# A change to a kernel

A Trainium2 kernel in raw Bass. Each change is traced through the code before it is run; then its result is given, and at the end why.

## The inputs

From the reference program:

~~~python
D_MODEL = 1024
BATCH = 1
SEQ = 1024
DEPTH = 2
CTX_LEN = 256
GRID_W = 64
D_MIX = D_MODEL
N_GROUPS = 4
GROUP_W = D_MIX // N_GROUPS
HEAD_DIM = 64
GROUP_HEADS = GROUP_W // HEAD_DIM
NORM_EPS = 1e-6
CONV_W = GROUP_W
MLA_HEADS = GROUP_HEADS
MLA_NOPE = HEAD_DIM
MLA_ROPE = HEAD_DIM // 2
MLA_QK = MLA_NOPE + MLA_ROPE
MLA_V = HEAD_DIM
MLA_W = MLA_HEADS * MLA_V
KV_RANK = D_MODEL // 8
ROPE_BASE = 10000.0
Q_BLOCK = 128
RWKV_HEADS = GROUP_HEADS
RWKV_N = HEAD_DIM
RWKV_W = GROUP_W
DECAY_LORA = 64
ICLR_LORA = 64
GATE_LORA = 128
RWKV_GN_EPS = 64e-5
RET_HEADS = GROUP_HEADS
RET_DK = HEAD_DIM
RET_DV = HEAD_DIM
RET_W = GROUP_W
RET_CHUNK = 128
RET_THETA_BASE = 10000.0
N_EXP = 16
CAP_FACTOR = 2
EXP_FF = D_MODEL
COLS_CONV = 3 * CONV_W
COLS_MLA = MLA_HEADS * MLA_QK + KV_RANK + MLA_ROPE
COLS_RWKV = 3 * RWKV_W + DECAY_LORA + ICLR_LORA + GATE_LORA
COLS_RET = 4 * RET_W
IN_COLS = COLS_CONV + COLS_MLA + COLS_RWKV + COLS_RET
~~~

The reference program's inputs, by name, type and shape:

~~~text
x: float32 [1, 1024, 1024]
c: float32 [1, 1024]
ctx: float32 [1, 256, 1024]
c_ctx: float32 [1024]
w_ada: float32 [2, 1024, 6144]
b_ada: float32 [2, 6144]
g_norm1: float32 [2, 1024]
g_norm2: float32 [2, 1024]
w_in: float32 [2, 1024, 3360]
w_out: float32 [2, 1024, 1024]
conv_w: float32 [2, 3, 256]
g_out_conv: float32 [2, 256]
g_kv_norm: float32 [2, 128]
w_uk: float32 [2, 128, 256]
w_uv: float32 [2, 128, 256]
g_q_norm: float32 [2, 96]
g_k_norm: float32 [2, 96]
g_out_mla: float32 [2, 256]
rwkv_mu: float32 [2, 1024]
rwkv_w0: float32 [2, 2, 256]
rwkv_w2: float32 [2, 2, 64, 256]
rwkv_a0: float32 [2, 2, 256]
rwkv_a2: float32 [2, 2, 64, 256]
rwkv_g2: float32 [2, 128, 256]
rwkv_k_k: float32 [2, 256]
rwkv_k_a: float32 [2, 256]
rwkv_r_k: float32 [2, 256]
g_ln_x: float32 [2, 256]
g_ret_norm: float32 [2, 256]
w_router: float32 [2, 1024, 16]
b_router: float32 [2, 16]
w_gate: float32 [2, 16, 1024, 1024]
w_up: float32 [2, 16, 1024, 1024]
w_down: float32 [2, 16, 1024, 1024]
~~~

## The kernel

This version passes the check below. Parts that the changes do not touch are left out, as marked.

~~~python
from contextlib import ExitStack
import numpy as np
import concourse.bass as bass
from concourse import mybir
ALU = mybir.AluOpType
ACT = mybir.ActivationFunctionType
F32 = mybir.dt.float32
I32 = mybir.dt.int32
U32 = mybir.dt.uint32
AX_X = mybir.AxisListType.X
P = 128
D = 1024
KT = D // P
CTX, SEQ = 256, 1024
T = CTX + SEQ
NT = T // P
NCT = CTX // P
# ... lines 18 to 20 left out
GW = 256
HD = 64
H = 4
QK = 96
C_MLA, C_RWKV, C_RET = 768, 1312, 2336
W_MLA, W_RET = 544, 1024
NE, FF = 16, 1024
CAPX, CAPC = 2 * SEQ // NE, 2 * CTX // NE
CH = 64
LEVELS = 6
DB = 16
TOP = (4, 5)
LWC = -float(np.exp(-0.5))
# ... lines 34 to 40 left out
    def up(self, n=1):
        self.made += n
        return self.sem, n
    def at(self, k):
        return self.sem, self.base + k
# ... lines 46 to 64 left out
def linker(eng, sig):
    def link(ins):
        ins.then_inc(*sig.up())
        eng.wait_ge(sig.sem, sig.made)
    return link
def constants():
    f = np.float32
    i = np.arange(P)
# ... lines 73 to 79 stand in the diff
        nlev[:, 0, s] = -((b % 2 == 1) & (a == b - 1)).astype(f)
        nlev[:, 1, s] = -((a % 2 == 1) & (b == a - 1)).astype(f)
    spread = np.zeros((P, DB, P), f)
    for n in range(DB):
        spread[:, n] = (i[:, None] % DB == n) & (i[:, None] // DB == i[None, :] // DB)
# ... lines 85 to 87 left out
    dmask = (i[:, None] % CH // DB == j[None, :] // DB).astype(f)
# ... lines 89 to 106 left out
    reset = np.ones((P, T), f)
# ... lines 108 to 123 left out
    out = dict(sel=np.tile(np.eye(32, dtype=f), (4, 1)), ident=np.eye(P, dtype=f), flip=np.ascontiguousarray(np.eye(P, dtype=f)[::-1]), ones=np.ones((P, P), f), blk=blk, masks=masks.reshape(P, -1),
               nlev=nlev.reshape(P, -1), spread=spread.reshape(P, -1), dsel=dsel, dmask=dmask, reset=reset, dmat=dmat.reshape(P, -1), xi=xi.reshape(P, -1),
               zeta=zeta.reshape(P, -1), gdec=gdec, rope_m=rm.reshape(SEQ, -1), rope_r=rr.reshape(SEQ, -1))
    return {k: np.ascontiguousarray(v.astype(f)) for k, v in out.items()}
class Bufs:
    def __init__(self, nc, ctx, stage):
        self.nc, self.ctx, self.stage = nc, ctx, stage
    def __call__(self, name, shape, dt=F32):
        return self.ctx.enter_context(self.nc.sbuf_tensor(f"{self.stage}_{name}", shape, dt))
# ... lines 133 to 138 left out
MOD_LOADS = KT
class ModRows:
    def __init__(self, nc, g, I, sb, blocks, bank, ring):
        self.nc, self.g, self.I, self.blocks, self.bank, self.ring = nc, g, I, blocks, bank, ring
# ... lines 143 to 146 left out
        sg = g.sg
        self.w_in, self.b_in = [sg(f"mod_in{i}") for i in range(ring)], [sg(f"mod_bias_in{b}") for b in range(len(blocks))]
        self.summed, self.used, self.ready, self.stored = sg("mod_mm"), sg("mod_used"), sg("mod_ready"), sg("stored")
    def load_bias(self, sp, b):
        l, c0 = self.blocks[b]
# ... lines 152 to 154 left out
    def load(self, sp, j):
        l, c0 = self.blocks[j // MOD_LOADS]
# ... lines 157 to 174 left out
    def store(self, sp, b):
        l, c0 = self.blocks[b]
        sp.wait_ge(*self.used.at(b + 1))
        for q in range(4):
            sp.dma_start(self.g.mod[l, :, c0 + 512 * q:c0 + 512 * q + 512], self.rows[32 * q:32 * q + 2, b]).then_inc(*self.stored.up(16))
# ... lines 180 to 184 left out
def stage_project(nc, g, I, l, M, need_ctx):
    sg, ps, hT, yT = g.sg, g.ps, g.hT, g.yT
# ... lines 187 to 197 left out
    for n, (c0, wd, kind, o) in enumerate(groups):
# ... lines 199 to 205 left out
    units = [x[1:] for x in items if x[0] == "unit"]
# ... lines 207 to 213 left out
    A_, B_, C_, D_ = range(4)
    P1, P2, P6, P5, P7, P4, P3 = range(1, 8)
    C11, C22, C21, C12 = range(1, 5)
    T1, T2, T3, T4 = range(1, 5)
    S1, S2, S3, S4 = range(1, 5)
    with ExitStack() as cx:
        sb = Bufs(nc, cx, f"p{l}")
        w = [first_weights(g), sb("w", [P, KT, 512])]
        S = sb("S", [P, 3, 4, SEQ // 2])
        TW = sb("T", [P, 4, 4, 256])
# ... lines 224 to 565 left out
    sg, ps, hT = g.sg, g.ps, g.hT
    QT, KTr, V = S["QT"], S["KT"], S["V"]
    w = mla_weights(g)
    HALF = W_MLA // 2
    LAT = slice(384, 512)
    with ExitStack() as cx:
        sb = Bufs(nc, cx, f"m{l}")
# ... lines 573 to 602 left out
        G = sb("G", [P, 2, KT])
# ... lines 604 to 727 left out
                def x_out(t):
                    act.wait_ge(*xtr.at(2 * t + 1))
                    if t == 0:
                        act.wait_ge(*xcd.at(n_coef))
                    s = 1 if t < NCT else 0
                    for k in range(4):
                        ins = nc.scalar.activation(hT[:, k, t * P:(t + 1) * P], ps[:, XB, k * P:(k + 1) * P],
                                                   ACT.Identity, bias=mc[:, s, 0, k:k + 1], scale=G[:, s, k:k + 1])
                    ins.then_inc(*xea.up())
# ... lines 737 to 829 left out
                def x_out(t):
                    dve.wait_ge(*xtr.at(2 * t + 2))
                    s = 1 if t < NCT else 0
                    for k in range(4, 8):
                        ins = nc.vector.tensor_scalar(hT[:, k, t * P:(t + 1) * P], ps[:, XB, (k - 4) * P:(k - 3) * P],
                                                      G[:, s, k:k + 1], mc[:, s, 0, k:k + 1], ALU.mult, ALU.add)
                    ins.then_inc(*xed.up())
# ... lines 837 to 977 left out
    sg, ps, yT = g.sg, g.ps, g.yT
# ... lines 979 to 981 left out
    units = [(t, h, NCT if t < NCT else NT) for t in qtiles for h in range(H)]
# ... lines 983 to 998 left out
        sb = Bufs(nc, cx, f"a{l}")
# ... lines 1000 to 1031 left out
                def turn(u, i):
                    n = place[u, i]
                    if i == 0:
                        pe.wait_ge(*ex.at(u + 1))
                    if n:
                        turned_out(pe, n - 1)
                    k0, nk = turn_groups(u)[i]
                    for k in range(nk):
                        ins = nc.tensor.transpose(ps[:, TB, k * P:(k + 1) * P], pr[:, u % NP, (k0 + k) * P:(k0 + k + 1) * P], g.ident)
                    ins.then_inc(*tg.up())
                def values(k):
                    turned_out(pe, place[2 * k + 1, len(turn_groups(2 * k + 1)) - 1])
                    if k:
                        pe.wait_ge(*ote.at(k))
                        pe.wait_ge(*od.at(k))
                    if k >= 3:
                        pe.wait_ge(*ye.at((k - 1) // 2))
                    nk = units[2 * k][2]
                    for kt in range(nk):
                        for h in range(2):
                            ins = nc.tensor.matmul(ps[HD * h:HD * h + HD, OB, 0:P], V[:, kt, units[2 * k + h][1]], pt[:, k % 2, h, kt],
                                                   start=(kt == 0), stop=(kt == nk - 1))
                    ins.then_inc(*pv.up())
# ... lines 1055 to 1142 left out
def stage_retention(nc, g, I, l, R_rwkv, need_ctx):
    sg, ps, yT = g.sg, g.ps, g.yT
    t_first = 0 if need_ctx else NCT
    with ExitStack() as cx:
        sb = Bufs(nc, cx, f"r{l}")
# ... lines 1148 to 1156 left out
        G = sb("G", [P, NT, GW])
# ... lines 1158 to 1173 left out
        with nc.Block() as block:
# ... lines 1175 to 1279 left out
            def _(pe):
# ... lines 1281 to 1288 left out
                def sums(t):
# ... lines 1290 to 1294 left out
                    for d in range(2):
                        for h in range(H):
                            hp, c = slice(HD * (h % 2), HD * (h % 2) + HD), h // 2 * P + HD * (h % 2)
# ... lines 1298 to 1306 left out
        sg.settle(stage_over=False)
# ... lines 1308 to 1313 left out
        with nc.Block() as block:
# ... lines 1315 to 1318 left out
            def _(pe):
                def scores(n):
                    ts = slice(tiles[n] * P, (tiles[n] + 1) * P)
                    if n >= 2:
                        pe.wait_ge(*ptd.at(n - 1))
                    for h in range(H):
                        hp = slice(HD * (h % 2), HD * (h % 2) + HD)
# ... lines 1326 to 1329 left out
                def outputs(n):
                    t, b = tiles[n], OB[n % 2]
                    ts = slice(t * P, (t + 1) * P)
# ... lines 1333 to 1343 left out
                def turned(n):
# ... lines 1345 to 1361 left out
            def _(dve):
# ... lines 1363 to 1375 left out
                def gated(n):
# ... lines 1377 to 1382 left out
                    nc.vector.tensor_tensor(on_, on_, G[:, tiles[n]], ALU.mult).then_inc(*od.up())
# ... lines 1384 to 1394 left out
            def _(pool):
                def state(n):
# ... lines 1397 to 1401 left out
                    nc.gpsimd.tensor_tensor(new, old, gd[:].unsqueeze(2).broadcast_to([P, 2, P]), ALU.mult).then_inc(*decayed.up())
# ... lines 1403 to 1414 left out
            def _(act):
                def put_out(n):
                    t = tiles[n]
                    act.wait_ge(*ytr.at(n + 1))
                    for i in range(2):
                        ins = nc.scalar.activation(yT[:, 6 + i, t * P:(t + 1) * P], ps[:, TB[n % 2], i * P:(i + 1) * P], ACT.Copy,
                                                   scale=gr[:, i:i + 1])
# ... lines 1422 to 1436 left out
def stage_rwkv_prep(nc, g, I, l, R, p):
    sg, ps, M = g.sg, g.ps, R["M"]
    A, G, E, KK, KS = *(R[n] for n in ("A", "G", "E", "KK")), R["KS"][p]
# ... lines 1440 to 1443 left out
    KR, BK, ET, tiny = R["KR"], R["BK"], R["ET"], R["tiny"]
    TD, dsel = R["TD"], R["dsel"]
# ... lines 1446 to 1448 left out
    bkd, dm, cd, rm, ru, rs = ([sg(f"rw_{n}{d}") for d in range(2)] for n in ("bkd", "dmm", "cmp", "spr", "rmul", "rsub"))
    def step(d, n):
        j = n if d == 0 else DB - 1 - n
        return j, slice(j + 1, DB) if d == 0 else slice(0, j)
    sqd, wm, am, ssm, acted, gxd, gd, exd, chain = (sg(n) for n in ("sq_done", "rw_wm", "rw_am", "rw_ssm", "evac_a", "rw_gx",
# ... lines 1454 to 1462 stand in the diff
            sp.dma_start(R["reset"][:], g.C["reset"]).then_inc(*small.up(16))
# ... lines 1464 to 1470 stand in the diff
            sp.wait_ge(*masks_in.at(64 if p == 0 else 16))
            sp.wait_ge(*small.at(32))
        @block.tensor
        def _(pe):
            def product(b, lhsT, rhs, spans):
# ... lines 1476 to 1493 stand in the diff
            cx, xx = SPANS[:1], SPANS[1:]
            product(0, *decay[0], cx)
            product(1, *decay[0], xx).then_inc(*wm.up())
# ... lines 1497 to 1507 left out
            product(0, g.blk, KK, cx).then_inc(*ssm.up())
            pe.wait_ge(*lnd.at(1))
            for d in range(2):
                pe.wait_ge(*bkd[d].at(1))
                for n in range(NB):
                    h, t = n % 2, n // 2
                    hp = slice(HD * h, HD * h + HD)
                    for c in range(4):
# ... lines 1516 to 1525 stand in the diff
                    if n == 0:
                        pe.wait_ge(*cd[d].at(1))
                    if n >= 2:
# ... lines 1529 to 1536 stand in the diff
                for (t0, tw, _), b in zip(allv, banks):
                    ins = nc.scalar.activation(dst[:, t0:t0 + tw], bank(ps, b, tw), ACT.Sigmoid, bias=bias)
                ins.then_inc(*acted.up())
            def affine(d, n):
                act.wait_ge(*acted.at(n))
                nc.scalar.activation(E[d][:], A[d][:], ACT.Identity, bias=R["oka"][:, p:p + 1], scale=R["ka"][:, p:p + 1]).then_inc(*kad.up())
            act.wait_ge(*wm.at(1))
            sigmoid(SG[0], (0, 1), R["w0"][:, 0, p:p + 1])
            nc.scalar.activation(KK[:], k, ACT.Square, scale=R["kk"][:, p:p + 1]).then_inc(*sqd.up())
# ... lines 1546 to 1558 left out
            nc.scalar.activation(KS[:], KS[:], ACT.Exp, scale=-0.5).then_inc(*g.rq.up())
            for d in range(2):
                act.wait_ge(*gxd.at(d + 1))
# ... lines 1562 to 1575 stand in the diff
            dve.wait_ge(*small.at(32))
            for d in range(2):
                nc.vector.tensor_copy(TD[:, d], dsel[:, 0:DB].unsqueeze(1).broadcast_to([P, NB, DB]))
            for d in range(2):
                dve.wait_ge(*acted.at(2 * d + 1))
                scan = nc.vector.tensor_tensor_scan(G[d][:], R["reset"][:], SG[d][:], 0.0, ALU.mult, ALU.add)
# ... lines 1582 to 1587 left out
                if d == 0:
                    nc.vector.tensor_tensor(GX[d][:], G[d][:], SG[d][:], ALU.subtract).then_inc(*gxd.up())
                else:
# ... lines 1591 to 1594 left out
                    nc.vector.tensor_tensor(G[d][:], GX[d][:], SG[d][:], ALU.add).then_inc(*gd.up())
            for d in range(2):
                dve.wait_ge(*kad.at(d + 1))
                nc.vector.tensor_tensor(E[d][:], E[d][:], k, ALU.mult).then_inc(*ed.up())
            dve.wait_ge(*g.rq.at(1))
            nc.vector.scalar_tensor_tensor(KK[:], k, R["kk"][:, p:p + 1], KS[:], ALU.mult, ALU.mult).then_inc(*kkd.up())
            dve.wait_ge(*kkd.at(1))
            dve.wait_ge(*ed.at(2))
            for d in range(2):
                nc.vector.tensor_tensor(A[d][:], A[d][:], KK[:], ALU.mult).then_inc(*akd.up())
# ... lines 1605 to 1613 stand in the diff
                for c, b in enumerate(DBANKS[d]):
                    a = slice(c * NT, c * NT + NT)
                    blocks = ps[:, b, 0:32 * NT].rearrange("p (b u n) -> p b u n", u=2, n=DB)
                    link(nc.vector.tensor_scalar(AD[:, d, a], blocks[:, :, 0], dsel[:, DB:DB + 1], None, ALU.mult))
                    ins = nc.vector.scalar_tensor_tensor(AD[:, d, a], blocks[:, :, 1], dsel[:, DB + 1:DB + 2], AD[:, d, a], ALU.mult, ALU.add)
# ... lines 1619 to 1621 left out
            for n in range(DB - 1):
                for d in range(2):
# ... lines 1624 to 1628 left out
                    nc.vector.tensor_tensor(TP[:, d, :, cols], ps[:, RING[d][n % 2], 0:NB * w].rearrange("p (b n) -> p b n", b=NB),
                                            TD[:, d, :, j:j + 1].broadcast_to([P, NB, w]), ALU.mult).then_inc(*ru[d].up())
                for d in range(2):
                    j, cols = step(d, n)
                    dve.wait_ge(*ru[d].at(n + 1))
# ... lines 1634 to 1639 stand in the diff
    sg.settle()
def stage_rwkv_scan(nc, g, I, l, R, p, need_ctx):
    sg, ps, M, yT = g.sg, g.ps, R["M"], g.yT
    KR, BK, ET, TD, BT = R["KR"], R["BK"], R["ET"], R["TD"], R["BYTOK"]
    order = [list(range(NT)), [1, 0] + list(range(NT - 1, NCT - 1, -1))]
    chunks = [[0, 1], [1, 0]]
    DD = (0, 1)
# ... lines 1647 to 1655 stand in the diff
        S = [sb(f"S{d}", [P, 3, CH]) for d in DD]
        LV, CA, YB = [0, 4], [2, 6], [3, 7]
# ... lines 1658 to 1664 stand in the diff
        def has_y(d, s):
            return need_ctx or order[d][s] >= NCT
        def n_y(d, s):
            return sum(has_y(d, u) for u in range(s))
# ... lines 1669 to 1677 stand in the diff
                def carry_r(d, s, q):
                    n, c = 2 * s + q, chunks[d][q]
                    if q == 0:
# ... lines 1681 to 1687 stand in the diff
                                               start=False, stop=True, skip_group_check=True)
                    ins.then_inc(*rm[d].up())
# ... lines 1690 to 1699 stand in the diff
                            pe.wait_ge(*ye[d].at(n_y(d, s)))
                        elif q == 1:
                            pe.wait_ge(*ym[d].at(2 * n_y(d, s) + 1))
                        for h in range(2):
                            nc.tensor.matmul(ps[HALF[h], YB[d], HALF[c]], S[d][HALF[h], n % 3], KE[d][HALF[h], s % 2, 1, HALF[c]],
                                             start=True, stop=False, skip_group_check=True)
                def carry_s(d, s, q):
                    n, c = 2 * s + q, chunks[d][q]
                    pe.wait_ge(*ue[d].at(n + 1))
                    for h in range(2):
                        ins = nc.tensor.matmul(ps[HALF[h], CA[d], Pc], keys(d, s, c, h), values(d, s, c, h), start=True, stop=True)
# ... lines 1711 to 1723 stand in the diff
                        for h in range(2):
# ... lines 1725 to 1738 stand in the diff
                    pe.wait_ge(*xe[d].at(s * NLV + v + 1))
# ... lines 1740 to 1786 stand in the diff
                    n, c = 2 * s + q, chunks[d][q]
                    k = 2 * order[d][s] + c
                    dve.wait_ge(*smm[d].at(n + 1))
                    nc.vector.scalar_tensor_tensor(S[d][:, (n + 1) % 3], S[d][:, n % 3], ET[d][:, 1, k:k + 1], ps[:, CA[d], Pc],
                                                   ALU.mult, ALU.add).then_inc(*su[d].up())
                def y_out(d, s):
                    if has_y(d, s):
# ... lines 1794 to 1796 left out
                        o = ps[:, YB[d], 0:P]
                        if s < order[1 - d].index(t):
                            nc.vector.tensor_copy(y, o).then_inc(*ye[d].up())
# ... lines 1800 to 1829 stand in the diff
                            carry_s(d, s - 1, 0)
                    for d in DD:
# ... lines 1832 to 1841 stand in the diff
            @block.gpsimd
# ... lines 1843 to 1861 stand in the diff
                            pool.wait_ge(*smm[d].at(2 * (s - 1)))
                        for a in range(2):
                            ins = nc.gpsimd.tensor_tensor(KE[d][:, s % 2, a].rearrange("p (c n) -> p c n", c=2),
                                                          KR[d][:, a, t * P:(t + 1) * P].rearrange("p (c n) -> p c n", c=2),
# ... lines 1866 to 1870 left out
            def _(act):
                def r_out(d, s, q):
                    n = 2 * s + q
                    act.wait_ge(*rm[d].at(n + 1))
                    nc.scalar.activation(RR[d][:], ps[:, CA[d], Rc], ACT.Copy, scale=-1.0).then_inc(*re[d].up())
                def u_out(d, s, q):
                    n, c = 2 * s + q, chunks[d][q]
                    act.wait_ge(*umm[d].at(n + 1))
# ... lines 1879 to 1881 left out
                def x_out(d, s, v):
                    act.wait_ge(*xm[d].at(s * NLV + v + 1))
                    nc.scalar.copy(X[d][:].rearrange("p u n -> p (u n)"), ps[:, LV[d], 0:P]).then_inc(*xe[d].up())
                for s in range(NT + 1):
                    inv, car = s < NT, s > 0
# ... lines 1887 to 1892 left out
                    for d in DD:
                        if inv:
                            x_out(d, s, 0)
                    for d in DD:
# ... lines 1897 to 1906 stand in the diff
    sp.dma_start(g.M[:, k, 0:D], I["w_out"][l, k * P:(k + 1) * P]).then_inc(*done.up(16))
# ... lines 1908 to 1914 stand in the diff
    with ExitStack() as cx:
        sb = Bufs(nc, cx, f"ro{l}")
        br = sb("br", [P, 2, P])
# ... lines 1918 to 1920 left out
        with nc.Block() as block:
# ... lines 1922 to 1948 left out
            def _(act):
                for p in range(2):
                    act.wait_ge(*ycd.at(p + 1))
                    nc.scalar.activation(SQ[p][:, al], YC[p][:, al], ACT.Square).then_inc(*sqd.up())
# ... lines 1953 to 1958 left out
                for p in range(2):
                    act.wait_ge(*lnd.at(p + 1))
                    nc.scalar.activation(RS[p][:, al], RS[p][:, al], ACT.Exp, scale=-0.5).then_inc(*g.rq.up())
# ... lines 1962 to 1990 left out
def affinity_rows(g, t):
    p0, c0 = (64, t) if t < NCT else (32 * ((t - NCT) // 4), (t - NCT) % 4)
    return g.aff[p0:p0 + NE, c0 * P:(c0 + 1) * P]
def stage_out(nc, g, I, l, need_ctx):
    sg, ps, yT, M = g.sg, g.ps, g.yT, g.M
    pairs = [(t, t + 1) for t in range(0 if need_ctx else NCT, NT, 2)]
    N = len(pairs)
    order = [t for a, b in pairs for t in (b, a)]
    A_, B_, C_, D_ = 0, 1, 2, 3
# ... lines 2000 to 2002 left out
    with ExitStack() as cx:
        sb = Bufs(nc, cx, f"o{l}")
# ... lines 2005 to 2008 left out
        br = sb("br", [P, NE])
# ... lines 2010 to 2022 left out
        T1, T2, T4 = (ws[:, i] for i in range(3))
# ... lines 2024 to 2044 left out
        lm, lte, sm, lgd, exd, afd, at, ae = sg("ro_lm"), sg("ro_lte"), sg("ro_sm"), sg("ro_lg"), sg("ro_ex"), sg("ro_aff"), sg("ro_at"), sg("ro_ae")
# ... lines 2046 to 2050 left out
        with nc.Block() as block:
            @block.sync
            def _(sp):
                for m in range(2):
                    sp.dma_start(xi_[:, m], g.x_rows(I, l, order[m])).then_inc(*x_in[m].up(16))
# ... lines 2056 to 2343 left out
    src = I[{"g": "w_gate", "u": "w_up", "d": "w_down"}[name[0]]][l, e].rearrange("(k p) f -> p k f", p=P)
# ... lines 2345 to 2348 left out
def stage_topk(nc, g, I, l, need_ctx):
    sg, ps = g.sg, g.ps
    HALF = SEQ // 2
    NP = 64 + NE if need_ctx else 32 + NE
    A, B, C = slice(0, NE), slice(32, 32 + NE), slice(64, 64 + NE)
    t0 = float(CTX if need_ctx else 0)
    with ExitStack() as cx:
        sb = Bufs(nc, cx, f"k{l}")
# ... lines 2357 to 2420 left out
def stage_moe(nc, g, I, l, need_ctx):
    sg, ps = g.sg, g.ps
    RW, w = MOE_RW, g.moe_w
    A_, B_, C_, D_, CB, CD, YB = 0, 1, 2, 3, 4, 5, 6
# ... lines 2425 to 2428 left out
    with ExitStack() as cx:
        sb = Bufs(nc, cx, f"e{l}")
# ... lines 2431 to 2470 left out
        with nc.Block() as block:
# ... lines 2472 to 2722 left out
            def _(dve):
# ... lines 2724 to 2743 left out
                def weight_sums(e, i):
# ... lines 2745 to 2748 left out
                    for q, m in enumerate("gu"):
# ... lines 2750 to 2760 left out
                        to, a, b = ((b11, b12, b11), (t2[:, q], b22, b11), (b12, b22, b12), (b21, t2[:, q], b21))[i]
                        nc.vector.tensor_tensor(to, a, b, ALU.subtract).then_inc(*td.up())
# ... lines 2763 to 2784 left out
                for e in range(NE):
# ... lines 2786 to 2798 left out
                    nc.vector.scalar_tensor_tensor(ye[:], bank(ps, YB, D), g.gate[:, 0, e:e + 1], rows[:], ALU.mult, ALU.mult).then_inc(*yd.up())
# ... lines 2800 to 2814 left out
def build(nc, I, C, out, dbg=None):
# ... lines 2816 to 2818 left out
    def dram(name, shape):
        if dbg is not None and name in dbg:
            return nc.dram_tensor("out_dbg_" + name, shape, F32, kind="ExternalOutput").ap()
        return nc.dram_tensor(name, shape, F32, kind=kind).ap()
# ... lines 2823 to 2826 left out
    g.C, g.out = C, out
# ... lines 2828 to 2835 left out
    with ExitStack() as ctx:
        g.sg = Signals(ctx, nc)
        fixed = Bufs(nc, ctx, "all")
        g.ps = ctx.enter_context(nc.psum_tensor("ps", [P, 8, 512], F32))
        tabs = fixed("tabs", [P, 3, P])
        g.ident, g.ones, g.blk = tabs[:, 0], tabs[:, 1], tabs[:, 2]
# ... lines 2842 to 2852 left out
        with nc.Block() as block:
# ... lines 2854 to 2858 left out
            def _(sp):
                for n, name in enumerate(("ident", "ones", "blk")):
                    sp.dma_start(tabs[:, n], C[name]).then_inc(*small.up(16))
                sp.dma_start(g.sel[:], C["sel"]).then_inc(*small.up(16))
                sp.wait_ge(*small.at(64))
        g.sg.settle()
        for l in range(DEPTH):
            need_ctx = l < DEPTH - 1
            with ExitStack() as lay:
                g.yT = lay.enter_context(nc.sbuf_tensor(f"yT{l}", [P, KT, T], F32))
                M = g.M = lay.enter_context(nc.sbuf_tensor(f"M{l}", [P, 8, T], F32))
                with ExitStack() as mix:
                    with ExitStack() as norm:
# ... lines 2872 to 2877 left out
                        stage_project(nc, g, I, l, M, need_ctx)
                    sb = Bufs(nc, mix, f"rw{l}")
                    R = dict(M=M, w0=sb("w0", [P, 2, 2]), a0=sb("a0", [P, 2, 2]), wa2=sb("wa2", [P, 2, GW]),
                             kk=sb("kk", [P, 2]), ka=sb("ka", [P, 2]), oka=sb("oka", [P, 2]), rk=sb("rk", [P, 2]), gln=sb("gln", [P, 2]),
# ... lines 2882 to 2896 stand in the diff
                                R["dsel"] = ob("dsel", [P, DB + 2])
                                R.update((n, ob(n, [P, 2, T])) for n in ("SG", "GX"))
# ... lines 2899 to 2902 left out
            with nc.sbuf_tensor(f"moe_w{l}", [P, MOE_RW, 4, 512], F32) as g.moe_w:
# ... lines 2904 to 2908 left out
def kernel(**inputs):
# ... lines 2910 to 2914 left out
    arrays, I, C = {}, {}, {}
# ... lines 2916 to 2918 left out
        I[name] = nc.dram_tensor(f"in_{name}_dram", a.shape, _mybir.dt.from_np(a.dtype), kind="ExternalInput").ap()
    for name, a in constants().items():
        arrays[f"const_{name}_dram"] = a
        C[name] = nc.dram_tensor(f"const_{name}_dram", a.shape, _mybir.dt.from_np(a.dtype), kind="ExternalInput").ap()
# ... lines 2923 to 2926 left out
~~~

## The check

Each version is built for the chip and then run in the instruction-level simulator with its race detector on. The run must end, and the outputs must be finite and agree with the reference within bounds. A version can fail by a data race, a semaphore race, a deadlock, NaN or inf, wrong values, a read of memory that it has not written, or a refusal by the build. The simulator fills memory that was never written with NaN and refuses most reads of bytes that still belong to an earlier tile. The race detector takes semaphore waits and drains, with what follows from them, as order. Queue order serves between TensorE's matmuls and transposes, except in the row-tile case below; on another engine it does not order a compute instruction's write after an earlier compute instruction's read, whatever the distance. It also counts as data races, when nothing orders them, two engines on one PSUM bank and 32-partition quadrant, reads included; two matmuls from different row tiles of one tiling mode into one bank and quadrant; and two Pool instructions in which different Q7 cores both read or both write the same 16 partitions, the cores being counted from each operand's start partition. A wait on an engine's compute instruction covers its earlier compute instructions. Most reads of SBUF or PSUM bytes last written under another tensor's name are refused, padding included.

## Change 1, to the kernel above

~~~diff
--- before.py
+++ after.py
@@ -73,7 +73,7 @@
     j = np.arange(CH)
     strict, incl = i[:, None] % CH < j[None, :], i[:, None] % CH <= j[None, :]
     after, from_ = i[:, None] % CH > j[None, :], i[:, None] % CH >= j[None, :]
-    masks = np.stack([np.stack([strict, strict, incl, incl], 1), np.stack([after, after, from_, from_], 1)], 1).astype(f)
+    masks = np.stack([np.stack([strict, incl, incl], 1), np.stack([after, from_, from_], 1)], 1).astype(f)
     nlev = np.zeros((P, 2, len(TOP), CH), f)
     for s, v in enumerate(TOP):
         a, b = i[:, None] % CH // (1 << v), j[None, :] // (1 << v)
@@ -1454,9 +1454,12 @@
                                                                     "rw_g", "rw_ex", "dve_chain"))
     ed, kkd, kad, akd, masks_in = sg("rw_e"), sg("rw_kk"), sg("rw_ka"), sg("rw_ak"), sg("rw_masks_in")
     allv, lnd, small = views(True), sg("ln_done"), sg("small_in")
-    turned, tok_out, ksd = sg("transposed"), sg("rw_tok"), sg("rw_ks")
-    BT, TBANKS = R["BYTOK"], (6, 3, 7, 4)
-    units = [(d, t) for t in range(NT) for d in range(2)]
+    turned, tok_all, tok_out, ksd = sg("transposed"), sg("rw_tok_all"), sg("rw_tok"), sg("rw_ks")
+    padded = sg("rw_padded")
+    BT, TBANKS = R["BYTOK"], ((3, 4), (6, 7))
+    HALF = [slice(0, CH), slice(CH, P)]
+    def chunked(a):
+        return a[:].rearrange("p (c n) -> p c n", n=CH)
     with nc.Block() as block:
         @block.sync
         def _(sp):
@@ -1464,7 +1467,7 @@
             sp.dma_start(dsel[:], g.C["dsel"]).then_inc(*small.up(16))
             if p == 0:
                 sp.dma_start(R["dmask"][:], g.C["dmask"]).then_inc(*masks_in.up(16))
-                sp.dma_start(R["masks"][:], g.C["masks"].rearrange("p (d a n) -> p d a n", d=2, a=4)).then_inc(*masks_in.up(16))
+                sp.dma_start(R["masks"][:], g.C["masks"].rearrange("p (d a n) -> p d a n", d=2, a=3)).then_inc(*masks_in.up(16))
                 sp.dma_start(R["nlev"][:], g.C["nlev"].rearrange("p (d a n) -> p d a n", d=2, a=len(TOP))).then_inc(*masks_in.up(16))
             sp.wait_ge(*gd.at(2))
             sp.dma_start(spread, g.C["spread"].rearrange("p (j n) -> p j n", j=DB)).then_inc(*masks_in.up(16))
@@ -1476,18 +1479,21 @@
                 for s, (t0, tw) in enumerate(spans):
                     ins = nc.tensor.matmul(ps[:, b + s, 0:tw], lhsT, rhs[:, t0:t0 + tw], start=True, stop=True)
                 return ins
-            def by_token(u):
-                d, t = units[u]
-                if u >= 4:
-                    pe.wait_ge(*tok_out.at(u - 3))
-                b = TBANKS[u % 4]
+            def by_token(t):
+                if t >= 2:
+                    pe.wait_ge(*tok_out.at(t - 1))
+                b = TBANKS[t % 2]
+                def turn(h, to, src, at):
+                    return nc.tensor.transpose(ps[:, b[h], to * CH:to * CH + CH], src[HALF[h], at * CH:at * CH + P], g.ident[HALF[h], HALF[h]])
+                for d in range(2):
+                    for c in range(2):
+                        turn(0, 3 * d + 1 + c, R["BKp"][d], 4 * t + 2 * c + 2)
+                        turn(1, 3 * d + 1 + c, R["BKp"][d], 4 * t + 2 * c + 1)
                 for c in range(2):
-                    own = slice(t * P + CH * c, t * P + CH * c + CH)
-                    for src, r, slot in ((BK[d][:, 0], 1, c), (BK[d][:, 1], 0, c), (M[:, 4 + p], 0, 2 + c)):
-                        for h in range(2):
-                            r0, c0 = CH * (1 - h if r else h), slot * P + CH * h
-                            ins = nc.tensor.matmul(ps[r0:r0 + CH, b, c0:c0 + CH], src[:, own], g.ident[:, CH * h:CH * h + CH], start=True, stop=True)
-                ins.then_inc(*turned.up())
+                    turn(0, 6 + c, M[:, 4 + p:7 + p].rearrange("p a n -> p (a n)"), 2 * t + c)
+                    turn(1, 6 + c, M[:, 3 + p:6 + p].rearrange("p a n -> p (a n)"), 2 * NT + 2 * t + c - 1)
+                turn(0, 0, R["BKp"][0], 4 * t)
+                turn(0, 3, R["BKp"][1], 4 * t).then_inc(*turned.up())
             pp = slice(p * P, (p + 1) * P)
             decay = [(R["wa2"][0:64, d, pp], M[0:64, 6]) for d in range(2)]
             rate = [(R["wa2"][64:128, d, pp], M[64:128, 6]) for d in range(2)]
@@ -1516,10 +1522,11 @@
                         cs = slice(t * P + 32 * c, t * P + 32 * c + 32)
                         r0 = CH * (1 - h) + 32 * (c % 2)
                         ins = nc.tensor.matmul(ps[r0:r0 + 32, DBANKS[d][c // 2], 32 * t:32 * t + 32],
-                                               BK[d][hp, 0, cs], KR[d][hp, 0, cs], start=True, stop=True)
+                                               BK[d][hp, 2 * t + c // 2, 0, 32 * (c % 2):32 * (c % 2) + 32], KR[d][hp, 0, cs], start=True, stop=True)
                 ins.then_inc(*dm[d].up())
             pe.wait_ge(*masks_in.at(64 if p == 0 else 16))
             pe.wait_ge(*acted.at(4))
+            pe.wait_ge(*padded.at(1))
             for n in range(DB - 1):
                 for d in range(2):
                     j, cols = step(d, n)
@@ -1529,8 +1536,8 @@
                         pe.wait_ge(*ru[d].at(n - 1))
                     nc.tensor.matmul(ps[:, RING[d][n % 2], 0:NB * (cols.stop - cols.start)].rearrange("p (b n) -> p b n", b=NB), spread[:, j],
                                      AD[:, d, :, cols], start=True, stop=True).then_inc(*rm[d].up())
-                for u in range(len(units) * n // (DB - 1), len(units) * (n + 1) // (DB - 1)):
-                    by_token(u)
+                for t in range(NT * n // (DB - 1), NT * (n + 1) // (DB - 1)):
+                    by_token(t)
         @block.scalar
         def _(act):
             def sigmoid(dst, banks, bias):
@@ -1562,14 +1569,22 @@
                 nc.scalar.activation(KR[d][:, 0], GX[d][:], ACT.Exp, scale=LWC).then_inc(*exd.up())
                 act.wait_ge(*gd.at(d + 1))
                 nc.scalar.activation(KR[d][:, 1], G[d][:], ACT.Exp, scale=LWC).then_inc(*exd.up())
-                nc.scalar.activation(BK[d][:, 0], G[d][:], ACT.Exp, scale=-LWC).then_inc(*exd.up())
+                nc.scalar.activation(BK[d][:, :, 0], chunked(G[d]), ACT.Exp, scale=-LWC).then_inc(*exd.up())
                 NC = T // CH
                 for a, b, w in (((1, 0, NC - 1), (0, 0, 1)) if d == 0 else ((0, 1, NC - 1), (NC - 1, 0, 1))):
                     nc.scalar.activation(ET[d][:, 1, a:a + w], ET[d][:, 0, b:b + w], ACT.Exp, scale=LWC)
             act.wait_ge(*ksd.at(1))
-            for u, (d, t) in enumerate(units):
-                act.wait_ge(*turned.at(u + 1))
-                nc.scalar.copy(BT[d][:, t].rearrange("p a n -> p (a n)"), ps[:, TBANKS[u % 4]]).then_inc(*tok_out.up())
+            both = R["wide"][:].rearrange("p a n -> p (a n)").rearrange("p (d t b n) -> p d t b n", d=2, t=NT, b=4)
+            for t in range(NT):
+                act.wait_ge(*turned.at(t + 1))
+                b = TBANKS[t % 2]
+                two = ps[:, b[0]:b[1] + 1:b[1] - b[0]]
+                rows_ = two[:, :, 0:6 * CH].rearrange("p h (d n) -> p h d n", d=2)
+                to = both[:, :, t].rearrange("p d b n -> p b d n")
+                nc.scalar.copy(to[:, 2:4], two[:, :, 6 * CH:8 * CH].unsqueeze(2).broadcast_to([P, 2, 2, P])).then_inc(*tok_all.up())
+                nc.scalar.copy(to[:, 0:2], rows_[:, :, :, CH:3 * CH]).then_inc(*tok_all.up())
+                act.wait_ge(*tok_all.at(2 * t + 2))
+                nc.scalar.copy(to[CH:P, 0], rows_[CH:P, 0, :, 0:2 * CH]).then_inc(*tok_out.up())
         @block.vector
         def _(dve):
             link = linker(dve, chain)
@@ -1605,9 +1620,9 @@
                 dve.wait_ge(*exd.at(3 * d + 3))
                 nc.vector.tensor_tensor(KR[d][:, 0], KR[d][:, 0], KK[:], ALU.mult)
                 nc.vector.tensor_tensor(KR[d][:, 1], KR[d][:, 1], r, ALU.mult)
-                link(nc.vector.tensor_tensor(BK[d][:, 1], E[d][:], BK[d][:, 0], ALU.mult))
+                link(nc.vector.tensor_tensor(BK[d][:, :, 1], chunked(E[d]), BK[d][:, :, 0], ALU.mult))
                 dve.wait_ge(*akd.at(d + 1))
-                nc.vector.tensor_tensor(BK[d][:, 0], BK[d][:, 0], A[d][:], ALU.mult).then_inc(*bkd[d].up())
+                nc.vector.tensor_tensor(BK[d][:, :, 0], BK[d][:, :, 0], chunked(A[d]), ALU.mult).then_inc(*bkd[d].up())
             dve.wait_ge(*masks_in.at(64 if p == 0 else 16))
             for d in range(2):
                 dve.wait_ge(*dm[d].at(1))
@@ -1634,6 +1649,10 @@
                     nc.vector.tensor_tensor(TD[:, d, :, cols], TD[:, d, :, cols], TP[:, d, :, cols], ALU.subtract).then_inc(*rs[d].up())
         @block.gpsimd
         def _(pool):
+            for d in range(2):
+                for e in (0, 2 * T + CH):
+                    ins = nc.gpsimd.memset(R["BKp"][d][:, e:e + CH], 0.0)
+            ins.then_inc(*padded.up())
             pool.wait_ge(*ed.at(2))
             pool.wait_ge(*bkd[1].at(1))
             nc.gpsimd.tensor_tensor(KS[:], E[0][:], E[1][:], ALU.add).then_inc(*ksd.up())
@@ -1647,9 +1666,9 @@
     HALF = [slice(0, CH), slice(CH, P)]
     with ExitStack() as cx:
         sb = Bufs(nc, cx, f"s{l}{p}")
-        UM = [sb(f"UM{d}", [P, 2, 2, 4, CH]) for d in DD]
+        UM = [sb(f"UM{d}", [P, 2, 2, 3, CH]) for d in DD]
         NL = [sb(f"NL{d}", [P, len(TOP), 2, CH]) for d in DD]
-        TS = [sb(f"TS{d}", [P, 2, 2, 2, CH]) for d in DD]
+        TS = [sb(f"TS{d}", [P, 3, 2, 2, CH]) for d in DD]
         X = [sb(f"X{d}", [P, 2, CH]) for d in DD]
         KE = [sb(f"KE{d}", [P, 2, 2, P]) for d in DD]
         RR = [sb(f"RR{d}", [P, CH]) for d in DD]
@@ -1658,7 +1677,7 @@
         Rc, Uc, Pc = slice(0, CH), slice(CH, 2 * CH), slice(2 * CH, 3 * CH)
         def sig(name):
             return [sg(f"rw_{name}{d}") for d in DD]
-        p0, p1, um, nl, ts, tx = sig("p0"), sig("p1"), sig("um"), sig("nl"), sig("ts"), sig("tx")
+        p0, p1, um, br, nl, ts, tx = sig("p0"), sig("p1"), sig("um"), sig("br"), sig("nl"), sig("ts"), sig("tx")
         xm, xe, tm, kd, rm, re = sig("xm"), sig("xe"), sig("tm"), sig("ke"), sig("rmm"), sig("re")
         umm, ue, smm, su, ym, ye = sig("umm"), sig("ue"), sig("smm"), sig("su"), sig("ym"), sig("ye")
         NLV = len(TOP)
@@ -1669,9 +1688,9 @@
         def toks(d, s, c):
             return slice(order[d][s] * P + CH * c, order[d][s] * P + CH * c + CH)
         def keys(d, s, c, h):
-            return BT[d][:, order[d][s], c, HALF[h]]
+            return BT[d][:, order[d][s], h, HALF[c]]
         def values(d, s, c, h):
-            return BT[d][:, order[d][s], 2 + c, HALF[h]]
+            return BT[d][:, order[d][s], 2 + h, HALF[c]]
         with nc.Block() as block:
             @block.tensor
             def _(pe):
@@ -1681,7 +1700,7 @@
                         pe.wait_ge(*kd[d].at(s + 1))
                     pe.wait_ge(*su[d].at(n + 1))
                     for h in range(2):
-                        nc.tensor.matmul(ps[HALF[1 - h], CA[d], Rc], UM[d][HALF[h], s % 2, c, 1], values(d, s, c, h)[HALF[h]],
+                        nc.tensor.matmul(ps[HALF[1 - h], CA[d], Rc], UM[d][HALF[h], s % 2, c, 0], values(d, s, c, h)[HALF[h]],
                                          start=True, stop=False, skip_group_check=True)
                     for h in range(2):
                         ins = nc.tensor.matmul(ps[HALF[1 - h], CA[d], Rc], KE[d][HALF[h], s % 2, 0, HALF[c]], S[d][HALF[h], n % 3],
@@ -1690,10 +1709,10 @@
                 def carry_u(d, s, q):
                     n, c = 2 * s + q, chunks[d][q]
                     if q == 0:
-                        pe.wait_ge(*ts[d].at((s + 1) * (NLV + 1)))
+                        pe.wait_ge(*ts[d].at((s + 1) * NLV))
                     pe.wait_ge(*re[d].at(n + 1))
                     for h in range(2):
-                        ins = nc.tensor.matmul(ps[HALF[1 - h], CA[d], Uc], TS[d][HALF[1 - h], s % 2, 1, c], RR[d][HALF[1 - h]], start=True, stop=True)
+                        ins = nc.tensor.matmul(ps[HALF[1 - h], CA[d], Uc], TS[d][HALF[1 - h], s % 3, 1, c], RR[d][HALF[1 - h]], start=True, stop=True)
                     ins.then_inc(*umm[d].up())
                     if has_y(d, s):
                         if q == 0 and n_y(d, s):
@@ -1711,13 +1730,13 @@
                     ins.then_inc(*smm[d].up())
                     if has_y(d, s):
                         for h in range(2):
-                            ins = nc.tensor.matmul(ps[HALF[h], YB[d], HALF[c]], values(d, s, c, h), UM[d][:, s % 2, c, 2 + h],
+                            ins = nc.tensor.matmul(ps[HALF[h], YB[d], HALF[c]], values(d, s, c, h), UM[d][:, s % 2, c, 1 + h],
                                                    start=False, stop=True, skip_group_check=True)
                         ins.then_inc(*ym[d].up())
                 def products(s, first):
                     for d in DD:
                         if first and s:
-                            pe.wait_ge(*ts[d].at(s * (NLV + 1)))
+                            pe.wait_ge(*ts[d].at(s * NLV))
                         elif not first:
                             pe.wait_ge(*p0[d].at(4 * s + 4))
                     for c in range(2):
@@ -1725,14 +1744,18 @@
                             for d in DD:
                                 a = d if first else 1 - d
                                 out = ps[HALF[h if a else 1 - h], LV[d] + c, 0:4 * CH].rearrange("p (b n) -> p b n", n=CH)[:, a:3 + h:2 + h - a]
-                                nc.tensor.matmul(out, BK[d][HALF[h], a, toks(d, s, c)], KR[d][HALF[h], :, toks(d, s, c)], start=True, stop=True) \
+                                nc.tensor.matmul(out, BK[d][HALF[h], 2 * order[d][s] + c, a], KR[d][HALF[h], :, toks(d, s, c)], start=True, stop=True) \
                                     .then_inc(*(p0 if first else p1)[d].up())
                 def level_x(d, s, v):
-                    pe.wait_ge(*nl[d].at(s * NLV + v + 1))
-                    pe.wait_ge(*ts[d].at(s * (NLV + 1) + v + 1))
+                    if v == 0:
+                        pe.wait_ge(*br[d].at(s + 1))
+                        pe.wait_ge(*nl[d].at(s + 1))
+                        pe.wait_ge(*um[d].at(s + 1))
+                    else:
+                        pe.wait_ge(*ts[d].at(s * NLV + v))
                     for c in range(2):
                         for h in range(2):
-                            ins = nc.tensor.matmul(ps[HALF[h], LV[d], c * CH:(c + 1) * CH], NL[d][HALF[h], v, c], TS[d][HALF[h], s % 2, 0, c],
+                            ins = nc.tensor.matmul(ps[HALF[h], LV[d], c * CH:(c + 1) * CH], NL[d][HALF[h], v, c], TS[d][HALF[h], s % 3, 0, c],
                                                    start=True, stop=True)
                     ins.then_inc(*xm[d].up())
                 def level_t(d, s, v):
@@ -1740,47 +1763,45 @@
                     for a in range(0 if v < NLV - 1 else 1, 2):
                         for c in range(2):
                             for h in range(2):
-                                T1 = TS[d][HALF[h], s % 2, 1, c]
+                                T1 = TS[d][HALF[h], s % 3, 1, c]
                                 left, right = ((T1, X[d][HALF[h], c]), (X[d][HALF[h], c], T1))[a]
                                 ins = nc.tensor.matmul(ps[HALF[h], LV[d] + 1, (2 * a + c) * CH:(2 * a + c + 1) * CH], left, right,
                                                        start=True, stop=True)
                     ins.then_inc(*tm[d].up())
                 for s in range(NT + 1):
                     inv, car = s < NT, s > 0
-                    if inv:
-                        products(s, True)
                     for d in DD:
                         if car:
                             carry_r(d, s - 1, 0)
                     if inv:
+                        products(s, True)
                         products(s, False)
                     for d in DD:
                         if car:
                             carry_u(d, s - 1, 0)
                     for d in DD:
+                        if inv:
+                            level_x(d, s, 0)
+                    for d in DD:
                         if car:
                             carry_s(d, s - 1, 0)
                     for d in DD:
                         if inv:
-                            level_x(d, s, 0)
+                            level_t(d, s, 0)
                     for d in DD:
                         if car:
                             carry_r(d, s - 1, 1)
                     for d in DD:
                         if inv:
-                            level_t(d, s, 0)
-                    for d in DD:
+                            level_x(d, s, 1)
                         if car:
                             carry_u(d, s - 1, 1)
                     for d in DD:
                         if inv:
-                            level_x(d, s, 1)
+                            level_t(d, s, 1)
                     for d in DD:
                         if car:
                             carry_s(d, s - 1, 1)
-                    for d in DD:
-                        if inv:
-                            level_t(d, s, 1)
             @block.vector
             def _(dve):
                 def carry_s(d, s, q):
@@ -1800,30 +1821,37 @@
                         else:
                             dve.wait_ge(ye[1 - d].sem, ye[1 - d].made)
                             nc.vector.tensor_tensor(y, y, o, ALU.add).then_inc(*ye[d].up())
+                def level_rows(d, s):
+                    dve.wait_ge(*(p0 if d == 0 else p1)[d].at(4 * s + 4))
+                    nc.vector.tensor_tensor(NL[d][:], ps[:, LV[d]:LV[d] + 2, 0:CH].unsqueeze(1).broadcast_to([P, NLV, 2, CH]),
+                                            R["nlev"][:, d].unsqueeze(2).broadcast_to([P, NLV, 2, CH]), ALU.mult).then_inc(*nl[d].up())
                 def masked(d, s):
-                    dve.wait_ge(*p1[d].at(4 * s + 4))
-                    nc.vector.tensor_tensor(UM[d][:, s % 2].rearrange("p h a n -> p h (a n)"), ps[:, LV[d]:LV[d] + 2, 0:4 * CH],
-                                            R["masks"][:, d].rearrange("p a n -> p (a n)").unsqueeze(1).broadcast_to([P, 2, 4 * CH]),
+                    dve.wait_ge(*(p1 if d == 0 else p0)[d].at(4 * s + 4))
+                    nc.vector.tensor_tensor(UM[d][:, s % 2].rearrange("p c a n -> p c (a n)"), ps[:, LV[d]:LV[d] + 2, CH:4 * CH],
+                                            R["masks"][:, d].rearrange("p a n -> p (a n)").unsqueeze(1).broadcast_to([P, 2, 3 * CH]),
                                             ALU.mult).then_inc(*um[d].up())
                 def block_rows(d, s):
                     dve.wait_ge(*tx[d].at(s + 1))
-                    T_ = TS[d][:, s % 2]
-                    nc.vector.transpose(T_[:, 0].rearrange("p u n -> p (u n)"), T_[:, 1].rearrange("p u n -> p (u n)")).then_inc(*ts[d].up())
+                    T_ = TS[d][:, s % 3]
+                    nc.vector.transpose(T_[:, 0].rearrange("p u n -> p (u n)"), T_[:, 1].rearrange("p u n -> p (u n)")).then_inc(*br[d].up())
                 def level_t(d, s, v):
                     dve.wait_ge(*tm[d].at(s * NLV + v + 1))
-                    dve.wait_ge(*ts[d].at(s * (NLV + 1) + v + 1))
+                    if v == 0:
+                        dve.wait_ge(*br[d].at(s + 1))
+                    else:
+                        dve.wait_ge(*ts[d].at(s * NLV + v))
                     a = 0 if v < NLV - 1 else 1
-                    T2 = TS[d][:, s % 2, a:2].rearrange("p a u n -> p (a u n)")
+                    T2 = TS[d][:, s % 3, a:2].rearrange("p a u n -> p (a u n)")
                     nc.vector.tensor_tensor(T2, T2, ps[:, LV[d] + 1, 2 * CH * a:4 * CH], ALU.add).then_inc(*ts[d].up())
                 for d in DD:
                     nc.vector.memset(S[d][:], 0.0).then_inc(*su[d].up())
+                for d in DD:
+                    block_rows(d, 0)
                 for s in range(NT + 1):
                     inv, car = s < NT, s > 0
                     for d in DD:
                         if inv:
-                            block_rows(d, s)
-                    for d in DD:
-                        if inv:
+                            level_rows(d, s)
                             masked(d, s)
                     for d in DD:
                         if car:
@@ -1832,10 +1860,14 @@
                         if inv:
                             level_t(d, s, 0)
                     for d in DD:
+                        if s + 1 < NT:
+                            block_rows(d, s + 1)
+                    for d in DD:
+                        if inv:
+                            level_t(d, s, 1)
+                    for d in DD:
                         if car:
                             carry_s(d, s - 1, 1)
-                        if inv:
-                            level_t(d, s, 1)
                     for d in DD:
                         if car:
                             y_out(d, s - 1)
@@ -1843,19 +1875,14 @@
             def _(pool):
                 for s in range(NT):
                     for d in DD:
-                        if s >= 2:
-                            pool.wait_ge(*umm[d].at(2 * (s - 1)))
+                        if s >= 3:
+                            pool.wait_ge(*umm[d].at(2 * (s - 2)))
                         t = order[d][s]
                         for c in range(2):
-                            ins = nc.gpsimd.tensor_tensor(TS[d][:, s % 2, 1, c].rearrange("p (b n) -> p b n", n=DB),
+                            ins = nc.gpsimd.tensor_tensor(TS[d][:, s % 3, 1, c].rearrange("p (b n) -> p b n", n=DB),
                                                           TD[:, d, c * NT + t].unsqueeze(1).broadcast_to([P, CH // DB, DB]),
                                                           R["dmask"][:].rearrange("p (b n) -> p b n", n=DB), ALU.mult)
                         ins.then_inc(*tx[d].up())
-                    for v in range(NLV):
-                        for d in DD:
-                            pool.wait_ge(*um[d].at(s + 1))
-                            nc.gpsimd.tensor_tensor(NL[d][:, v], UM[d][:, s % 2, :, 0],
-                                                    R["nlev"][:, d, v].unsqueeze(1).broadcast_to([P, 2, CH]), ALU.mult).then_inc(*nl[d].up())
                     for d in DD:
                         t = order[d][s]
                         if s >= 2:
@@ -1897,10 +1924,10 @@
                         if car:
                             r_out(d, s - 1, 1)
                     for d in DD:
+                        if inv:
+                            x_out(d, s, 1)
                         if car:
                             u_out(d, s - 1, 1)
-                        if inv:
-                            x_out(d, s, 1)
         sg.settle()
 W_EARLY, W_LATE = (0, 1, 2, 3, 6), (4, 5, 7)
 def load_w_out(sp, g, I, l, k, done):
@@ -1908,7 +1935,8 @@
 def stage_rwkv_out(nc, g, I, l, R, need_ctx):
     sg, ps, M = g.sg, g.ps, R["M"]
     y, v = [g.yT[:, 4 + p] for p in range(2)], [M[:, 4 + p] for p in range(2)]
-    YC, SQ, RS = ([R[n][p][:, a] for p in range(2)] for n, a in (("KR", 0), ("KR", 1), ("BK", 0)))
+    YC, SQ = ([R["KR"][p][:, a] for p in range(2)] for a in range(2))
+    RS = [R["BKp"][p][:, 0:T] for p in range(2)]
     vw = views(need_ctx)
     spans = [(s, t0, tw) for s, (t0, tw) in enumerate(SPANS) if need_ctx or s > 0]
     al = slice(vw[0][0], T)
@@ -2882,15 +2910,16 @@
                              g2=sb("g2", [P, GW]),
                              tiny=sb("tiny", [P, 1]))
                     stage_retention(nc, g, I, l, R, need_ctx)
-                    R.update(masks=sb("masks", [P, 2, 4, CH]), nlev=sb("nlev", [P, 2, len(TOP), CH]), dmask=sb("dmask", [P, CH]), TD=sb("TD", [P, 2, 2 * NT, DB]), KR=[sb(f"KR{d}", [P, 2, T]) for d in range(2)], BK=[sb(f"BK{d}", [P, 2, T]) for d in range(2)],
+                    R.update(masks=sb("masks", [P, 2, 3, CH]), nlev=sb("nlev", [P, 2, len(TOP), CH]), dmask=sb("dmask", [P, CH]), TD=sb("TD", [P, 2, 2 * NT, DB]), KR=[sb(f"KR{d}", [P, 2, T]) for d in range(2)], BKp=[sb(f"BK{d}", [P, 2 * T + 2 * CH]) for d in range(2)],
                              ET=[sb(f"ET{d}", [P, 2, T // CH]) for d in range(2)], KS=[sb(f"KS{p}", [P, T]) for p in range(2)])
+                    R["BK"] = [b[:, CH:CH + 2 * T].rearrange("p (c a n) -> p c a n", a=2, n=CH) for b in R["BKp"]]
                     for p in range(2):
                         with ExitStack() as pr:
                             tb = Bufs(nc, pr, f"rp{l}{p}")
                             wide = tb("wide", [P, 8, T])
-                            R["G"], R["reset"], R["KK"] = [wide[:, 0], wide[:, 1]], wide[:, 2], wide[:, 4]
+                            R["wide"], R["G"], R["reset"], R["KK"] = wide, [wide[:, 0], wide[:, 1]], wide[:, 2], wide[:, 4]
                             R["A"], R["E"] = [wide[:, 3], wide[:, 5]], [wide[:, 6], wide[:, 7]]
-                            R["BYTOK"] = [wide[:, 4 * d:4 * d + 4].rearrange("p a n -> p (a n)").rearrange("p (t a n) -> p t a n", t=NT, a=4)
+                            R["BYTOK"] = [wide[:, 4 * d:4 * d + 4].rearrange("p a n -> p (a n)").rearrange("p (t b n) -> p t b n", t=NT, b=4)
                                           for d in range(2)]
                             with ExitStack() as one:
                                 ob = Bufs(nc, one, f"ro{l}{p}")
~~~

### Trace

1. The diff, hunk by hunk.
 - Constants: `masks` drops one strict column, 4 to 3.
 - Prep signals: `tok_all` and `padded` are new, and `TBANKS` becomes ((3, 4), (6, 7)).
 - Prep loads: the `masks` DMA has a=3.
 - Prep PE: `by_token(t)` becomes 64-row transposes out of `BKp` and `M`. The `dm` product uses the new BK index, and `padded` is waited on.
 - Prep ACT: BK is written in chunks. Three copies per tile go into `wide`.
 - Prep DVE and Pool: BK views are chunked, and four pad memsets are added.
 - Scan buffers: `UM` has 3 slots, `TS` has 3 turns, and `br` is new.
 - Scan PE: `keys`, `values`, the `UM` indices and the `ts` counts change, and issue is reordered.
 - Scan DVE: `level_rows` makes `NL` straight from PSUM, `masked` reads slots 1 to 3, and `block_rows` runs one step ahead.
 - Scan Pool: the `NL` products go and `TS` is mod 3. Scan ACT: `x_out` goes before `u_out`.
 - `stage_rwkv_out`: `RS` lies in `BKp`. Build: new shapes.

2. `BKp` in blocks of 64: block 0 is a pad, block 1+2k+a holds operand a of chunk k (k = 0..19), and block 41 is a pad. The memsets at e = 0 and 2*T+CH = 2624 = 41*64 cover both pads.
 - Does any transpose read past the end? At t=9, c=1, `turn(0, ..., 4*t+2*c+2)` starts at block 40 and ends with 41, inside [P, 2688].
 - The pads are written under the same tensor's name. `pe.wait_ge(*padded.at(1))` precedes every `by_token`, and the increment sits on the last memset, so it covers the earlier three.

3. Are keys placed as before? The old code put a=0 of half h on rows HALF[1-h] and a=1 on rows HALF[h].
 - For h=1, start block 4t+2c+1 gives a=0 on rows 0-63 and a=1 on rows 64-127, in slot 3d+1+c. That is right.
 - For h=0, slot 3d+1+c has a=1 of chunk 2t+c on rows 0-63 but a=0 of the following chunk on rows 64-127. The right a=0 is on rows 64-127 of slot 3d+c, where slot 3d starts at block 4t.
 - `nc.scalar.copy(to[CH:P, 0], rows_[CH:P, 0, :, 0:2 * CH])` repairs exactly those rows, after `act.wait_ge(*tok_all.at(2 * t + 2))`. The overwrite is ordered.

4. Values: for h=0, block 2t+c of M[:, 4+p] lands on rows 0-63. For h=1, flattened block 20+k-1 puts chunk k on rows 64-127.
 - At k=0 the other rows come from M[:, 3+p], and at the h=0 end from M[:, 5+p] or M[0:64, 6], which the decay product also reads. Those values fill the U half.
 - `carry_r` takes only `[HALF[h]]`. The `u_out` body (1879 to 1881) is left out, so whether it fills the other half through `values` is not visible.

5. Transpose legality: input [64, 128], identity [64, 64] on the same partitions, output [128, 64] fp32 in PSUM.
 - Rows 0-63 and 64-127 are different row tiles. h=0 goes only to b[0] and h=1 only to b[1], so they never share a bank.
 - Reuse of a pair two tiles later waits for `tok_out.at(t - 1)`, behind all three copies.
 - The first `by_token` is at n=1 (10*2//15 = 1), after the `cd` waits and `acted.at(4)`. The per-instruction shapes [P,2,2,128] match on both sides.

6. ACT overwrites `wide`, which holds G, which ACT itself reads earlier. DVE waits for `exd.at(3 * d + 3)`, PE for `bkd`, and ACT for `turned`, so those reads are ordered first. `ksd` covers E.

7. Masks in the scan: `out` for a=0 takes slots {0, 2+h}, for a=1 {1, 2+h}. Columns CH:4*CH are slots 1, 2, 3, with strict, incl, incl. Slot 0 times `nlev` needs no strict mask: `nlev` is nonzero only in blocks already above (or below) the diagonal. The `UM` index shift from 1 to 0 and from 2+h to 1+h agrees.

8. Who gates the PSUM reads of those slots? `products` uses `a = d if first else 1 - d`, with `p0` for the first call and `p1` for the second.
 - d=0: the first call writes a=0 (slots 0, 2, 3) and counts p0[0]. The second writes a=1 (slots 1, 2, 3) and counts p1[0].
 - d=1: the other way round, so slot 0 comes with p1[1].
 - `level_rows` waits for `(p0 if d == 0 else p1)[d].at(4 * s + 4)`. For d=0, s=0 that is p0[0] at 4.

9. Does PE touch banks LV[0]+c after p0[0] = 4? Yes: `products(s, False)` writes `ps[HALF[h if a else 1 - h], LV[d] + c, ...]`. For d=0, a=1 that means banks 0 and 1, with h=0 on rows 0-63 and h=1 on rows 64-127, hence every quadrant.
 - `level_rows(0, 0)` reads `ps[:, LV[d]:LV[d] + 2, 0:CH]`, which is banks 0 and 1 on all 128 partitions. The columns differ, but bank and quadrant are the same.
 - The only wait before the second products is `pe.wait_ge(*p0[d].at(4 * s + 4))`, PE's own count. It does not wait for `nl[0]`. DVE does not wait for p1[0] until `masked(0, s)`, which comes after `level_rows(0, s)`.

10. Could an earlier DVE wait order it? Before `level_rows(0, 0)` DVE only does the memsets and `block_rows(d, 0)`, which wait on `tx` from Pool. None depends on p1[0]. At s=5 the previous DVE waits concern step 4 and PE's second products of step 5 come later. So the pair is unordered on every trip.
 - The Trainium skill's PSUM page says accesses by two engines to one bank × quadrant collide even at disjoint columns. The race detector counts the same.
 - The version before waited in `masked` for p1[d], behind direction d's products of both calls, so the fault is new.

11. For d=1, p1[1] at 4s+4 lies behind both calls, as PE completes in program order, so `level_rows(1, s)` is safe. The next writer of LV, `level_x(d, s, 0)`, waits for `br`, `nl` and `um`. That closes the rest of the bank reuse.

12. Deadlock: PE at step s goes carry_r 0, products, carry_u 0, level_x 0, carry_s 0, level_t 0, carry_r 1, level_x 1 with carry_u 1, level_t 1, carry_s 1.
 - DVE does rows, masked, carry_s 0, level_t 0, block_rows(s+1), level_t 1, carry_s 1, y_out. Each wait looks back. `block_rows(s+1)` waits for Pool, whose `umm.at(2 * (s - 2))` is already past.
 - ACT's x_out before u_out agrees with PE's order per d. `ts` now counts two per step, matching NLV = 2. No cycle appears in what is printed.

13. Rewriting `NL` at s+1 comes after DVE's wait on `tm` for level 1, which follows the last read in `level_x`. `TS` growth is 1 KiB per d and `UM` shrinks by 1 KiB per d, so space hardly moves.

14. Ranking: the layout rewrite closes. The unordered PSUM pair of step 9 stands at s=0 in the first scan and needs no particular schedule. The forecast is a data race between DVE's `level_rows(0, s)` and PE's second products in banks 0 and 1. The left-out `u_out` body is only a lesser uncertainty.

Verdict before the run: it fails with a data race (chance of passing: 5 in 100).

### Result

The version failed with a data race.

~~~text
PsumBankConflict: PSUM bank conflict (core 0): PE WRITE(ps) and the earlier DVE READ(ps) both use PSUM bank 0, partitions 0-31, and nothing orders them: the earlier instruction is DVE instruction #777 and engine PE is only synchronized with DVE instructions through #772.
Prior Instruction I-8225 : DVE TensorTensor wait:S[signal10]>=15 out=[dt.float32@s00_NL0_set:[[256, 128], [1, 256]]] in=[dt.float32@ps_set:[[4096, 128], [0, 2], [512, 2], [1, 64]], dt.float32@rw0_nlev_set:[[256, 128], [64, 2], [0, 2], [1, 64]]] op=AluOpType.mult  update:S[signal18]++1
Current Instruction I-6830 :  PE Matmult wait:S[signal11]>=15 out=[dt.float32@ps_set+64:[[4096, 64], [1, 128]]] in=[dt.float32@rw0_KR0_set:[[2560, 64], [1280, 2], [1, 64]], dt.float32@rw0_BK0_set+128:[[2688, 64], [1, 64]]] start_tensor_calc=True stop_tensor_calc=True tile_size=(64, 64) tile_position=(0, 0)  update:S[signal12]++1
~~~

## Trying a fix

Step 9 found it: DVE TensorTensor I-8225, `level_rows(0, s)`, reads bank 0 after `p0[0]` alone, while PE I-6830, from `products(s, False)`, writes bank 0 at `ps_set+64`. The DVE read must wait for `p1[d]`, behind both calls; a PE wait on `nl` would stall the products instead.

~~~diff
--- before.py
+++ after.py
@@ -1823,5 +1823,5 @@
                             nc.vector.tensor_tensor(y, y, o, ALU.add).then_inc(*ye[d].up())
                 def level_rows(d, s):
-                    dve.wait_ge(*(p0 if d == 0 else p1)[d].at(4 * s + 4))
+                    dve.wait_ge(*p1[d].at(4 * s + 4))
                     nc.vector.tensor_tensor(NL[d][:], ps[:, LV[d]:LV[d] + 2, 0:CH].unsqueeze(1).broadcast_to([P, NLV, 2, CH]),
                                             R["nlev"][:, d].unsqueeze(2).broadcast_to([P, NLV, 2, CH]), ALU.mult).then_inc(*nl[d].up())
~~~

All four second products of a direction finish before its `NL` read, and `level_x` already waits for `nl` and `um` before PE writes those banks again. `masked` follows on DVE, so its own wait stays satisfied. No count, buffer or wait cycle is added: `products(s, False)` needs nothing from DVE at step s. The risk left is a later fault that the first one hid, likely in the left-out `u_out` body or in the values; the printed index changes agree. Chance of passing: 85 in 100.

The patched version passed the check.

The passing run bears out the forecast: the d=0 read in `level_rows` now comes behind the d=0 products of both calls. `p1[0]` is not behind the whole second call, as the try has it: the last d=1 product, in bank 5, is issued after it, but `level_rows(0, s)` does not read that bank. The patched version was not run on a chip. The wait cures the fault and keeps `NL` made straight from PSUM; it gives up only the overlap of that read with the second products. The forecast's mention of `u_out` guessed at left-out lines, and the passing run shows no fault there.

## Why change 1 failed

The rule goes by bank and 32-partition quadrant, not by address, so disjoint columns protect nothing. It comes from the check, and from the Trainium skill's PSUM page. The kernel before the change read these products out of PSUM only in `masked`, behind `p1[d]`.

A chip would be harmed when the accesses overlap: the same page reports status 1004 and wrong data for colliding reads (this kernel: not run).

The trace in hindsight. The forecast of the trace was right. Step 9 decided it, and step 10 ruled out any other wait.

Step 5 says "The per-instruction shapes [P,2,2,128] match on both sides"; this is true of the first two copies, but the third, into `to[CH:P, 0]`, is [64, 2, 128] on both sides.

Step 4 left open the left-out body of `u_out`. The patched version does not touch it and passed, so the values in the U half do not break this check.

Step 10 says that at s=5 the previous DVE waits concern step 4; `block_rows(d, 5)`, issued in trip 4, has by then also waited for step 5's `tx`, but that count comes from Pool and does not order PE's second products, so the conclusion holds.

To carry over. When a PSUM read is moved ahead so that it waits only for the matmuls writing its own columns, check whether later matmuls write other columns of the same bank and quadrant before anything makes them wait for that read.
